# A change to a kernel

A Trainium2 kernel in Tile. Each change is traced through the code before it is run; then its result is given, and at the end why.

## The inputs

From the reference program:

~~~python
D_MODEL = 1024
BATCH = 1
SEQ = 128
DEPTH = 2
DEC_BATCH = 1
DEC_SEQ = 512
PAST_LEN = 128
N_GROUPS = 4
GROUP_W = D_MODEL // N_GROUPS
HEAD_DIM = 64
CONV_CH = GROUP_W
CONV_WIDTH = 3
SGU_W = GROUP_W
SGU_HEADS = SGU_W // HEAD_DIM
CHUNK = 128
MLA_HEADS = 4
MLA_NOPE = 64
MLA_ROPE = 32
MLA_V = GROUP_W // MLA_HEADS
MLA_Q_LORA = D_MODEL // 4
MLA_KV_LORA = D_MODEL // 8
SWA_HEADS = GROUP_W // HEAD_DIM
SWA_KV_HEADS = 2
SWA_GROUP = SWA_HEADS // SWA_KV_HEADS
SWA_WINDOW = 128
SWA_BLOCK = 128
Q_BLOCK = 128
MLP_HIDDEN = 4 * D_MODEL
GRID_W = 64
ROPE_THETA = 10000.0
EPS = 1e-6
N_MOD = 6
IN_COLS = 3 * CONV_CH + 2 * SGU_W + MLA_Q_LORA + MLA_KV_LORA + MLA_ROPE + (SWA_HEADS + 2 * SWA_KV_HEADS) * HEAD_DIM
MLA_SCALE = (MLA_NOPE + MLA_ROPE) ** -0.5
SWA_SCALE = HEAD_DIM ** -0.5
NEG_INF = -1e30
kernel_name = 'hybrid_flow_prefix_step'
~~~

The reference program's inputs, by name, type and shape:

~~~text
x_prompt: float32 [1, 128, 1024]
x_sample: float32 [1, 512, 1024]
cache_mla_ckv: float32 [1, 2, 128, 128]
cache_mla_kpe: float32 [1, 2, 128, 32]
cache_swa_k: float32 [1, 2, 128, 2, 64]
cache_swa_v: float32 [1, 2, 128, 2, 64]
c: float32 [1, 1024]
c_ctx: float32 [1024]
w_ada: float32 [2, 1024, 6144]
b_ada: float32 [2, 6144]
norm1: float32 [2, 1024]
norm2: float32 [2, 1024]
w_in: float32 [2, 1024, 2208]
conv_w: float32 [2, 3, 256]
sgu_norm: float32 [2, 256]
sgu_w: float32 [2, 4, 128, 128]
sgu_b: float32 [2, 4, 128]
mla_q_norm: float32 [2, 256]
mla_w_q_up: float32 [2, 256, 384]
mla_kv_norm: float32 [2, 128]
mla_w_kv_up: float32 [2, 128, 512]
swa_sink: float32 [2, 4]
w_out: float32 [2, 1024, 1024]
mlp_w1: float32 [2, 1024, 4096]
mlp_w2: float32 [2, 4096, 1024]
final_norm: float32 [1024]
~~~

## The kernel

This version passes the check below. Parts that the changes do not touch are left out, as marked.

~~~python
from contextlib import ExitStack
import numpy as np
import concourse.bass as bass
import concourse.tile as tile
from concourse import mybir
from concourse._compat import with_exitstack
from concourse.masks import make_identity
F32 = mybir.dt.float32
F32R = mybir.dt.float32r
BF16 = mybir.dt.bfloat16
AF = mybir.ActivationFunctionType
ALU = mybir.AluOpType
AX = mybir.AxisListType
PSUM = bass.MemoryType.PSUM
D = 1024
KT = 8
LAT = 512
CTX = 128
TOK = LAT + CTX
DEPTH = 2
HID = 4096
EPS = 1e-6
MLA_SCALE = 96 ** -0.5
SWA_SCALE = 0.125
GELU_C = 0.044715
K_FIRST = (0, 1, 2, 3, 6, 7, 4, 5)
K_PAIRS = (0, 4, 1, 5, 2, 6, 3, 7)
NB = 4
C1 = ((1, 1),)
C2 = ((1, 1, 0), (1, 0, 0), (1, 1, 0), (1, 0, 0), (1, 0, 0), (1, 0, 0), (1, 0, 0), (1, 0, 0), (0, 1, 0))
GELU_S = float(np.sqrt(2.0 / np.pi))
HALVES = ((0, 384), (384, 256))
HT = TOK // 2
REGIONS = (((0, 384, 0),), ((384, 128, 0), (512, 128, 1)))
U_SQ, U_SK, U_AC, U_AX, U_AB = 0, 2, 3, 5, 7
U_W1 = 9
U_W2 = 41
N_UNITS = 73
V_BADA, V_N1, V_N2, V_QN, V_CW, V_SB, V_END = 0, 48, 56, 64, 66, 72, 76
R_KV, R_SG, R_SINK, R_END = 0, 128, 384, 388
@with_exitstack
def step_kernel(ctx, tc, xT, wf, wt, wt3, wo1, wo2, wq, wkvs, wada, wnat, wnat2, vec, rows, fnorm, cvec, cache, kpec,
                masks, rope_s, rope_q, rope_k, o_y, o_ckv, o_kpe, o_k, o_v):
    nc = tc.nc
    const = ctx.enter_context(tc.tile_pool(name="const", bufs=1))
    pool_a = ctx.enter_context(tc.tile_pool(name="pa", bufs=12))
    pool_b = ctx.enter_context(tc.tile_pool(name="pb", bufs=6))
    pool_p = ctx.enter_context(tc.tile_pool(name="pp", bufs=5))
    rawp = ctx.enter_context(tc.tile_pool(name="raw", bufs=3))
    hlp = ctx.enter_context(tc.tile_pool(name="hl", bufs=4))
    t2 = ctx.enter_context(tc.tile_pool(name="t2", bufs=3))
    sm = ctx.enter_context(tc.tile_pool(name="sm", bufs=2))
    mm = ctx.enter_context(tc.tile_pool(name="mm", bufs=2, space=PSUM))
    fl = ctx.enter_context(tc.tile_pool(name="fl", bufs=2, space=PSUM))
    s2 = ctx.enter_context(tc.tile_pool(name="s2", bufs=2, space=PSUM))
    phase = {}
    def open_phase(name, **pools):
        phase["stack"] = ExitStack()
        for key, bufs in pools.items():
            phase[key] = phase["stack"].enter_context(
                tc.tile_pool(name=f"{key}_{name}", bufs=bufs, reuse_waits="tile"))
    def close_phase():
        phase.pop("stack").close()
    uid = [0]
    def nm(s):
        uid[0] += 1
        return f"{s}_{uid[0]}"
    turn = [0]
    def bank(s="bk", which=None):
        if which is None:
            which = turn[0]
            turn[0] ^= 1
        return (mm, fl)[which].tile([128, 512], F32, tag=("mm", "fl")[which], name=nm(s))
    def bank2(s="bk2"):
        return s2.tile([128, 2, 512], F32, tag="s2", name=nm(s))
    def ta(shape, s, dt=F32R):
        return pool_a.tile(shape, dt, tag="a", name=nm(s))
    def tb(shape, s, dt=F32R):
        return pool_b.tile(shape, dt, tag="b", name=nm(s))
    def tp(shape, s):
        return pool_p.tile(shape, F32, tag="p", name=nm(s))
    def tt(shape, s, dt=F32R):
        return phase["pt"].tile(shape, dt, tag="t", name=nm(s))
    def pair():
        return [ta([128, 2, TOK], "y") for _ in range(2)]
    def tmp2(shape, s):
        return t2.tile(shape, F32, tag="t2", name=nm(s))
    def f(ap):
        return ap.bitcast(F32)
    x = const.tile([128, KT, TOK], F32, name="x")
    cb = const.tile([128, 2, D], F32, name="cb")
    cs = const.tile([128, 2, KT], F32, name="cs")
    nc.sync.dma_start(out=cs, in_=cvec)
    vecs = []
    for l in range(DEPTH):
        vecs.append(const.tile([128, V_END], F32, name=f"vec{l}"))
# ... lines 97 to 99 left out
    ident = const.tile([128, 128], F32, name="ident")
    make_identity(nc, ident)
    ones = const.tile([128, 1], F32, name="ones")
    nc.vector.memset(ones, 1.0)
    mhalf = const.tile([128, 8], F32, name="mhalf")
    nc.gpsimd.memset(mhalf, -0.5)
    fn = const.tile([128, KT], F32, name="fn")
    def late_consts():
        nc.sync.dma_start(out=vecs[1], in_=vec[1])
        nc.sync.dma_start(out=fn, in_=fnorm)
    ce = const.tile([128, 2, KT], F32, name="ce")
# ... lines 111 to 114 left out
    def broadcast_c():
        for g in range(2):
            for j in range(2):
                ps = bank("cb")
                for i in range(4):
                    k = 4 * j + i
                    nc.tensor.matmul(ps[:, 128 * i:128 * (i + 1)], lhsT=cs[:, g, k:k + 1].to_broadcast([128, 128]),
                                     rhs=ident, start=True, stop=True)
                nc.scalar.copy(cb[:, g, 512 * j:512 * (j + 1)], ps)
    modt = [const.tile([128, 2, 48], F32, name=f"mod{l}") for l in range(DEPTH)]
    mods = [[modt[l][:, g, :] for g in range(2)] for l in range(DEPTH)]
    gains = [[[const.tile([128, KT], F32, name=f"gain{l}{g}{n}") for n in range(2)] for g in range(2)]
             for l in range(DEPTH)]
    def ada_tile(l, ct, pool=None):
        raw = pool([128, D], "adaw", F32) if pool else rawp.tile([128, D], F32, tag="raw", name=nm("adaw"))
        nc.sync.dma_start(out=raw, in_=wada[l, ct])
        junk = bank2("junk").rearrange("p a b -> p (a b)")
        for g in range(2):
            nc.vector.tensor_tensor_reduce(
                out=raw if g else junk, in0=raw, in1=cb[:, g, :], op0=ALU.mult, op1=ALU.add, scale=1.0,
                scalar=vecs[l][:, V_BADA + ct:V_BADA + ct + 1], accum_out=mods[l][g][:, ct:ct + 1])
        v, k = divmod(ct, KT)
        if v in (1, 4):
            gain(l, v // 4, k, 1)
    def gain(l, n, k, w):
        base, c0 = (V_N1, V_N2)[n], (KT, 4 * KT)[n] + k
        for g in range(2):
            nc.vector.scalar_tensor_tensor(
                out=gains[l][g][n][:, k:k + w], in0=mods[l][g][:, c0:c0 + w], scalar=1.0,
                in1=vecs[l][:, base + k:base + k + w], op0=ALU.add, op1=ALU.mult)
    class AdaRows:
        def __init__(self, k0, nk):
            self.k0, self.nk = k0, nk
            self.ps = bank2("adar") if nk == 4 else bank("adar").rearrange("p (v n) -> p v n", v=2)
        def step(self, k, raw):
            w = 128 * self.nk
            for v in range(2):
                nc.tensor.matmul(self.ps[0:2, v, :], lhsT=cs[:, :, k], rhs=raw[:, w * v:w * v + w],
                                 start=(k == 0 and (v == 0 or self.nk == 4)),
                                 stop=(k == KT - 1 and (v == 1 or self.nk == 4)))
# ... lines 155 to 170 left out
    def ada_stream():
        for v in range(2, 6):
            for k in range(KT):
                yield 0, v * KT + k
        for ct in range(48):
            yield 1, ct
    ada_it = ada_stream()
    def ada_steps(n, pool=None):
        for _ in range(n):
            t = next(ada_it, None)
            if t is not None:
                ada_tile(*t, pool)
    def load_unit(src, n=1024):
        raw = rawp.tile([128, 1024], F32, tag="raw", name=nm("raw"))
        nc.sync.dma_start(out=raw[:, :n], in_=src)
        hl = hlp.tile([128, 2, 1024], F32R, tag="hl", name=nm("hl"))
        nc.scalar.copy(hl[:, 0, :n], raw[:, :n])
        nc.vector.tensor_sub(hl[:, 1, :n], raw[:, :n], f(hl[:, 0, :n]))
        return hl
    def transpose(out, src):
        nc.tensor.transpose(out, src, ident)
    def mm3(out, lhs, rhs, start, stop, more=False):
        nc.tensor.matmul(out, lhsT=lhs[0], rhs=rhs[0], start=start, stop=False, skip_group_check=more)
        nc.tensor.matmul(out, lhsT=lhs[0], rhs=rhs[1], start=False, stop=False, skip_group_check=more)
        nc.tensor.matmul(out, lhsT=lhs[1], rhs=rhs[0], start=False, stop=stop, skip_group_check=more)
    def split(h_out, l_out, src):
        nc.scalar.copy(h_out, src)
        nc.vector.tensor_sub(l_out, src, f(h_out))
    class Norm:
        def __init__(self):
            self.rb = None
            self.s = tp([128, TOK], "ss")
        def add(self, k, t0, n):
            if k == 0:
                nc.scalar.activation(self.s[:, t0:t0 + n], x[:, k, t0:t0 + n], AF.Square)
                return
            sq = tmp2([128, 384], "sq")
            nc.scalar.activation(sq[:, :n], x[:, k, t0:t0 + n], AF.Square)
            nc.vector.tensor_add(self.s[:, t0:t0 + n], self.s[:, t0:t0 + n], sq[:, :n])
        def start(self):
            for k in range(KT):
                for t0, n in HALVES:
                    self.add(k, t0, n)
            self.rb = tp([128, TOK], "rbs")
            for half in range(2):
                rb = self.rstd(half)
                t0, n = HALVES[half]
                nc.scalar.copy(self.rb[:, t0:t0 + n], rb[:, :n])
        def rstd(self, half):
            t0, n = HALVES[half]
            nt = n // 128
            two = bank2("rb")
            rb, ps = two[:, 0, :], two[:, 1, :]
            for i in range(nt):
                nc.tensor.matmul(ps[:, i:i + 1], lhsT=self.s[:, t0 + 128 * i:t0 + 128 * (i + 1)],
                                 rhs=ones, start=True, stop=True)
            st = sm.tile([128, 2, 4], F32, tag="nst", name=nm("nst"))
# ... lines 228 to 235 left out
    def first_modulate():
        h = [ta([128, 2, TOK], "h") for _ in range(KT)]
        ar = AdaRows(0, 4)
        norm = Norm()
        broadcast_c()
        norm.start()
        for k in range(KT):
            raw = (tb if k % 2 == 0 or k >= 6 else tt)([128, D], "adan", F32)
            nc.sync.dma_start(out=raw, in_=wnat[k])
            ar.step(k, raw)
        ts = [None] * KT
        for i in range(3):
            two = ta([128, 2, TOK], "xr", F32)
            ts[2 * i], ts[2 * i + 1] = two[:, 0, :], two[:, 1, :]
        ts[6], ts[7] = tp([128, TOK], "xr"), tp([128, TOK], "xr")
        for k in range(KT):
            nc.vector.tensor_mul(ts[k], x[:, k, :], norm.rb)
        ar.finish()
        for k in (6, 7):
            ada_tile(0, k, tb)
            ada_tile(0, KT + k, tb)
        ar = AdaRows(4, 2)
        for k in range(0, KT, 2):
            raw = tb([128, 2, 512], "adan", F32)
            nc.sync.dma_start(out=raw, in_=wnat2[:, k:k + 2, :])
            for i in range(2):
                ar.step(k + i, raw[:, i, :])
        ar.finish()
        for k in K_FIRST:
            t = ts[k]
            for t0, n, g in ((0, LAT, 0), (LAT, CTX, 1)):
                nc.scalar.activation(t[:, t0:t0 + n], t[:, t0:t0 + n], AF.Identity,
                                     scale=gains[0][g][0][:, k:k + 1], bias=mods[0][g][:, k:k + 1])
            nc.scalar.copy(h[k][:, 0, :], t)
            nc.vector.tensor_sub(h[k][:, 1, :], t, f(h[k][:, 0, :]))
        late_consts()
        return h
    class Modulate:
        def __init__(self, norm, l, which):
            self.norm, self.l, self.which, self.sh = norm, l, which, (0, 24)[which]
            self.h, self.rb = [None] * KT, [None] * 2
            self.hf = None
        def step(self, half, k):
            if half == 0:
                self.h[k] = ta([128, 2, TOK], "h")
            if k == 0:
                self.rb[half] = self.norm.rstd(half)
            b0 = HALVES[half][0]
            t = tmp2([128, 384], "mt")
            for t0, n, g in REGIONS[half]:
                o = t0 - b0
                nc.vector.scalar_tensor_tensor(
                    out=t[:, o:o + n], in0=x[:, k, t0:t0 + n], scalar=gains[self.l][g][self.which][:, k:k + 1],
                    in1=self.rb[half][:, o:o + n], op0=ALU.mult, op1=ALU.mult)
            for t0, n, g in REGIONS[half]:
                o = t0 - b0
                shift = mods[self.l][g][:, self.sh + k:self.sh + k + 1]
                hh = self.h[k][:, 0, t0:t0 + n]
                nc.scalar.activation(hh, t[:, o:o + n], AF.Identity, bias=shift)
                if self.hf is not None:
                    nc.scalar.activation(self.hf[k % 4][:, k // 4, t0:t0 + n], t[:, o:o + n], AF.Identity,
                                         bias=shift)
                nc.vector.scalar_tensor_tensor(
                    out=self.h[k][:, 1, t0:t0 + n], in0=t[:, o:o + n], scalar=shift,
                    in1=f(hh), op0=ALU.add, op1=ALU.subtract)
    class Final:
        def __init__(self, norm):
            self.norm, self.rb, self.h = norm, [None] * 2, None
        def step(self, half, k):
            t0, n = HALVES[half]
            if k == 0:
                self.rb[half] = self.norm.rstd(half)
            if k % 2 == 0:
                self.y = ta([128, 2, 384], "yo", F32)
            nc.vector.scalar_tensor_tensor(out=self.y[:, k % 2, :n], in0=x[:, k, t0:t0 + n], scalar=fn[:, k:k + 1],
                                           in1=self.rb[half][:, :n], op0=ALU.mult, op1=ALU.mult)
            if k % 2:
                (nc.sync if k % 4 == 1 else nc.scalar).dma_start(out=o_y[:, k - 1:k + 1, t0:t0 + n],
                                                                 in_=self.y[:, :, :n])
    class Blocks(Modulate):
        def keep(self):
            self.hf = [cb.rearrange("p a b -> p (a b)")[:, :2 * TOK].rearrange("p (a b) -> p a b", a=2)]
            self.hf += [tb([128, 2, TOK], "hf", F32) for _ in range(3)]
        def sums(self, s):
            if s == 0:
                self.op = {k: [None] * 4 for k in ("b11", "b21", "b22", "t1", "t2", "t3", "t4")}
            op = self.op
            if s % 2 == 0:
                t3 = phase["me"].tile([128, 2, 2, HT], F32R, tag="t3", bufs=1, name=nm("t3")) if s else \
                    tb([128, 2, 2, HT], "t3")
                for k, two in (("t2", ta([128, 2, 2, HT], "t2")), ("t3", t3), ("t1", ta([128, 2, 2, HT], "t1"))):
                    op[k][s], op[k][s + 1] = two[:, 0], two[:, 1]
            h1, h2 = self.h[s], self.h[4 + s]
            op["b11"][s], op["b21"][s], op["b22"][s] = h1[:, :, :HT], h2[:, :, :HT], h2[:, :, HT:]
            op["t4"][s] = h1[:, :, HT:]
            fx = self.hf[s]
            b11, b12, b21, b22 = fx[:, 0, :HT], fx[:, 0, HT:], fx[:, 1, :HT], fx[:, 1, HT:]
            t3, t2_ = tmp2([128, HT], "t3"), tmp2([128, HT], "t2")
            nc.vector.tensor_sub(t3, b12, b22)
            nc.vector.tensor_sub(b12, b11, b12)
            nc.vector.tensor_add(t2_, b22, b12)
            nc.vector.tensor_sub(b21, b21, t2_)
            for k, src in (("t2", t2_), ("t3", t3), ("t1", b12), ("t4", b21)):
                split(op[k][s][:, 0, :], op[k][s][:, 1, :], src)
    def act(h, k, t0, n):
        return h[k][:, 0, t0:t0 + n], h[k][:, 1, t0:t0 + n]
    def gate_add(ps, m, half, l, gate, norm):
        b0 = HALVES[half][0]
        for t0, n, g in REGIONS[half]:
            nc.vector.scalar_tensor_tensor(
                out=x[:, m, t0:t0 + n], in0=ps[:, t0 - b0:t0 - b0 + n],
                scalar=mods[l][g][:, gate + m:gate + m + 1], in1=x[:, m, t0:t0 + n],
                op0=ALU.mult, op1=ALU.add)
        if norm is not None:
            norm.add(m, *HALVES[half])
    def layer(l, h, next_norm, nxt):
        vl = vecs[l]
        lay = phase["lay"]
        wide = tt([128, 768], "wide", F32)
        nc.sync.dma_start(out=wide, in_=masks)
        msk = lay.tile([128, 768], BF16, tag="msk", name=nm("msk"))
        nc.vector.tensor_copy(msk, wide)
        row = lay.tile([128, R_END], F32, tag="row", name=nm("row"))
        nc.sync.dma_start(out=row, in_=rows[l].partition_broadcast(128))
        nsink = lay.tile([128, 4], F32, tag="nsink", name=nm("nsink"))
        nc.vector.tensor_scalar_mul(nsink, row[:, R_SINK:R_SINK + 4], -1.0)
        sink = row[:, R_SINK:R_SINK + 4]
        def tm_block(srcs, kn, cols, evac):
            seq = (0, 1, 3, 2) if l == 0 else (0, 1, 2, 3)
            us = {i: load_unit(srcs[i], kn * cols) for i in seq}
            ks = [i * kn + k for i in seq for k in range(kn)]
            if l == 0:
                ada_steps(4, tt)
            for tiles in ((0, 1, 2), (3, 4)):
                if len(tiles) == 3:
                    pss = {t: bank("tm") for t in tiles}
                else:
                    two = bank2("tm")
                    pss = {t: two[:, i, :] for i, t in enumerate(tiles)}
                for i in seq:
                    u = us[i]
                    for t in tiles:
                        for k in range(kn):
# ... lines 379 to 384 left out
        st = lay.tile([128, 3, 8], F32, tag="st", name=nm("st"))
        rstd = lay.tile([128, 3, 8], F32, tag="rstd", name=nm("rstd"))
        def tm_rstd(kind, tiles, width, pre=1.0):
            a, b = tiles[0], tiles[-1] + 1
            nc.vector.tensor_scalar(out=st[:, kind, a:b], in0=st[:, kind, a:b], scalar1=pre / width,
                                    scalar2=EPS, op0=ALU.mult, op1=ALU.add)
            nc.gpsimd.tensor_tensor(out=rstd[:, kind, a:b], in0=st[:, kind, a:b], in1=mhalf[:, a:b], op=ALU.pow)
        def sumsq(kind, t, src):
            junk = tmp2([128, 256], "junk")
            nc.scalar.activation(junk[:, :src.shape[-1]], src, AF.Square, accum_out=st[:, kind, t:t + 1])
# ... lines 395 to 425 left out
        def gelu2(out, ps):
            a = tmp2([128, 256], "ga")
            nc.scalar.activation(a, ps, AF.Square)
            nc.vector.scalar_tensor_tensor(out=a, in0=a, scalar=1.0 / GELU_C, in1=ps, op0=ALU.add, op1=ALU.mult)
            nc.scalar.activation(a, a, AF.Tanh, scale=GELU_S * GELU_C)
            nc.vector.scalar_tensor_tensor(out=out, in0=a, scalar=1.0, in1=ps, op0=ALU.add, op1=ALU.mult)
# ... lines 432 to 446 left out
        kl = lay.tile([128, 2, TOK], F32R, tag="kx", name=nm("kl")) if stacked else None
        HN = (slice(0, 64), slice(64, 128))
        def split_k(o, n, src):
            if not stacked:
                split(kw[:, 0, o:o + n], kw[:, 1, o:o + n], src)
                return
            for i in range(2):
                nc.scalar.copy(kw[HN[i], i, o:o + n], src[HN[i]])
                nc.vector.tensor_sub(kl[HN[i], i, o:o + n], src[HN[i]], f(kw[HN[i], i, o:o + n]))
        def both_halves():
            for t in (kw, kl) if stacked else ():
                for i in range(2):
                    nc.gpsimd.dma_start(out=t[HN[1 - i], i, :], in_=t[HN[i], i, :])
        def split_q(q, src):
            if not stacked:
                split(q[:, 0, 0:LAT], q[:, 1, 0:LAT], src)
                return
            for i in range(2):
                nc.scalar.copy(q[HN[i], i, 0:LAT], src[HN[i]])
                nc.vector.tensor_sub(q[HN[1 - i], i, 0:LAT], src[HN[i]], f(q[HN[i], i, 0:LAT]))
        vw = tb([128, 5, 2, 2, 64], "vw")
        vctx = lay.tile([128, 128], F32, tag="vctx", name=nm("vctx"))
# ... lines 469 to 490 left out
        tm_block([wt3[l, i] for i in range(4)], 2, 288, evac_q)
        ws = load_unit(wkvs[l, :, 512:1024], 512)
        wsH, wsL = (ws[:, s, 0:512].rearrange("p (h q) -> p h q", h=4) for s in range(2))
        for hd in range(4):
            if hd % 2 == 0:
                two = bank2("sgu")
            ps = two[:, hd % 2, :]
            d0 = 64 * hd
            mm3(ps[:, :320], (wsH[:, hd, :], wsL[:, hd, :]),
                (vhl[0][:, :, d0:d0 + 64], vhl[1][:, :, d0:d0 + 64]), True, True)
            nc.vector.scalar_tensor_tensor(
                out=u_t[:, :, d0:d0 + 64], in0=ps[:, :320].rearrange("p (t d) -> p t d", t=5),
                scalar=vl[:, V_SB + hd:V_SB + hd + 1], in1=u_t[:, :, d0:d0 + 64],
                op0=ALU.add, op1=ALU.mult)
        fillers = [wf[l, U_SK], wf[l, U_SQ], wf[l, U_SQ + 1]]
        fillers += [wf[l, un + c] for c in range(2) for un in (U_AC, U_AX, U_AB)] + [wo1[l, m] for m in range(8)]
        loaded = []
        def next_unit():
            while fillers and len(loaded) < 2:
                src = fillers.pop(0)
                loaded.append(load_unit(src, src.shape[-1]))
            return loaded.pop(0)
        def fm_tile():
# ... lines 514 to 523 left out
            if l == 0:
                ada_steps(1)
            return out
        def run(gen):
            for _ in gen:
                pass
# ... lines 530 to 534 left out
        xc = lay.tile([128, 3, 128], F32, tag="xc", name=nm("xc"))
# ... lines 536 to 557 left out
        def sgu_fm():
            for c in range(2):
                for t0, n in HALVES:
                    ps = bank("sgut", 1)
                    for i in range(n // 128):
                        transpose(ps[:, 128 * i:128 * (i + 1)], u_t[:, t0 // 128 + i, 128 * c:128 * (c + 1)])
                    yield
                    nc.scalar.activation(y_sgu[c][:, 0, t0:t0 + n], ps[:, :n], AF.Copy, scale=0.5)
                    nc.vector.scalar_tensor_tensor(
                        out=y_sgu[c][:, 1, t0:t0 + n], in0=ps[:, :n], scalar=0.5,
                        in1=f(y_sgu[c][:, 0, t0:t0 + n]), op0=ALU.mult, op1=ALU.subtract)
        y_conv = pair()
        cbuf = [None] * 4
        def conv_c(c):
            pc = yield from fm_tile()
            t, y = tt([128, TOK], "ct", F32), tp([128, TOK], "cy")
            cbuf[2 * c], cbuf[2 * c + 1] = t, y
            for (t0, n), ps in zip(HALVES, pc):
                nc.scalar.copy(t[:, t0:t0 + n], ps[:, :n])
        def conv_x(c):
            t, y = cbuf[2 * c], cbuf[2 * c + 1]
            px = yield from fm_tile()
            for (t0, n), ps in zip(HALVES, px):
                nc.vector.tensor_mul(t[:, t0:t0 + n], t[:, t0:t0 + n], ps[:, :n])
            w = vl[:, V_CW + 3 * c:V_CW + 3 * c + 3]
            nc.scalar.activation(y, t, AF.Copy, scale=w[:, 1:2])
            for a, b in ((0, LAT), (LAT, TOK)):
                nc.vector.scalar_tensor_tensor(out=y[:, a + 1:b], in0=t[:, a:b - 1], scalar=w[:, 0:1],
                                               in1=y[:, a + 1:b], op0=ALU.mult, op1=ALU.add)
                nc.vector.scalar_tensor_tensor(out=y[:, a:b - 1], in0=t[:, a + 1:b], scalar=w[:, 2:3],
                                               in1=y[:, a:b - 1], op0=ALU.mult, op1=ALU.add)
        def conv_b(c):
            y = cbuf[2 * c + 1]
            pb = yield from fm_tile()
            for (t0, n), ps in zip(HALVES, pb):
                nc.vector.tensor_mul(y[:, t0:t0 + n], y[:, t0:t0 + n], ps[:, :n])
            split(y_conv[c][:, 0, :], y_conv[c][:, 1, :], y)
        y_swa = pair()
        RNG = ((0, 3), (0, 4), (1, 4), (2, 3))
        MSK = (384, 128, 128, 0)
        ORDER = ((0, 1, 2, 3), (2, 3, 4, 1))
        def finish(pv, dst, kt, r0, q0, n):
            yt = tmp2([128, 256], "yt")
            r = slice(r0, r0 + 64)
            nc.scalar.copy(yt[0:64, :n], pv[64:128, :n])
            nc.vector.tensor_add(yt[r, :n], pv[0:64, :n], yt[0:64, :n])
            split(dst[kt][r, 0, q0:q0 + n], dst[kt][r, 1, q0:q0 + n], yt[r, :n])
        PS, PTS = {}, {}
        def swa_front(i):
            hq, hf = divmod(i, 2)
            n, g = divmod(hq, 2)
            r = slice(64 * n, 64 * n + 64)
            S = bank2("S")
            P = PS[i] = [tp([128, 512], "P") for _ in range(2)]
            a = sm.tile([128, 4, 2], F32, tag="as", name=nm("as"))
            for j in range(2):
                c = 2 * hf + j
                k0, kn = RNG[c]
                w = 128 * kn
                if stacked:
                    for t in (kw, kl):
                        nc.tensor.matmul(S[:, j, :w], lhsT=qw[g][:, n, 128 * c:128 * c + 128],
                                         rhs=t[:, n, 128 * k0:128 * k0 + w], start=t is kw, stop=t is kl)
                    continue
                mm3(S[:, j, :w], (qw[g][r, 0, 128 * c:128 * c + 128], qw[g][r, 1, 128 * c:128 * c + 128]),
                    (kw[r, 0, 128 * k0:128 * k0 + w], kw[r, 1, 128 * k0:128 * k0 + w]), True, True)
            for j in range(2):
                c = 2 * hf + j
                w = 128 * RNG[c][1]
                nc.vector.tensor_tensor_reduce(
# ... lines 628 to 637 left out
        def swa_back(i):
            hq, hf = divmod(i, 2)
            n, g = divmod(hq, 2)
            P = PS.pop(i)
            PT = [tt([128, 2, 2, 256], "PT") for _ in range(2)]
            kts = ORDER[hf]
            for b in range(2):
                ps = bank("pt", 0)
                for i in range(2):
                    kt = kts[2 * b + i]
                    js = [j for j in range(2) if 0 <= kt - RNG[2 * hf + j][0] < RNG[2 * hf + j][1]]
                    for jj, j in enumerate(js):
                        lk = kt - RNG[2 * hf + j][0]
                        transpose(ps[:, 256 * i + 128 * jj:256 * i + 128 * jj + 128],
                                  P[j][:, 128 * lk:128 * lk + 128])
# ... lines 653 to 657 left out
            seq = [(0, 0), (1, 0), (0, 1), (1, 1), (0, 3), (1, 3), (1, 2), (0, 2)]
            for z, (s, i) in enumerate(seq):
                kt = kts[i]
                q0, qn = (0, 256) if i < 3 else ((128, 128) if hf == 0 else (0, 128))
                lhs = vw[:, kt, n, :, :].rearrange("p s d -> p (s d)") if s == 0 else vw[:, kt, n, 0, :]
                nc.tensor.matmul(pv[0:128 if s == 0 else 64, q0:q0 + qn], lhsT=lhs, rhs=PT[i // 2][:, s, i % 2, :qn],
                                 start=(z == 0), stop=(z == len(seq) - 1))
            finish(pv, y_swa, n, 64 * g, 256 * hf, 256)
        def ctx_softmax(S, P, snk):
            a = sm.tile([128, 4, 4], F32, tag="ac", name=nm("ac"))
# ... lines 668 to 685 left out
        def ctx_transpose(P):
            ps = bank("ptc", 0)
            for i in range(4):
                transpose(ps[:, 128 * i:128 * i + 128], P[:, i, :])
            nc.scalar.copy(P.rearrange("p a b -> p (a b)"), ps)
        def swa_ctx_front():
            S2 = bank2("sc")
            S = [S2[:, i // 2, 128 * (i % 2):128 * (i % 2) + 128] for i in range(4)]
            for hq in range(4):
                n, g = divmod(hq, 2)
                r = slice(64 * n, 64 * n + 64)
                nc.tensor.matmul(S[hq], lhsT=xc[r, g, :], rhs=xc[r, 2, :], start=True, stop=True)
            P = PS["ctx"] = tt([128, 4, 128], "pc", F32)
            ctx_softmax(S, P, True)
            yield
        def swa_ctx_back():
            P = PS.pop("ctx")
            ctx_transpose(P)
            yield
            pv = bank("pvc", 0).rearrange("p (n q) -> p n q", n=4)
            for hq in range(4):
                n, g = divmod(hq, 2)
                nc.tensor.matmul(pv[64 * g:64 * g + 64, n, :], lhsT=vctx[:, 64 * n:64 * n + 64],
                                 rhs=P[:, hq, :], start=True, stop=True)
            for n in range(2):
                split(y_swa[n][:, 0, LAT:], y_swa[n][:, 1, LAT:], pv[:, n, :])
        def out_tile(m, half, parts, nrm):
            t0, n = HALVES[half]
            ps = bank("out", 1)
            for i, (k, u, c0) in enumerate(parts):
                mm3(ps[:, :n], (u[:, 0, c0:c0 + 128], u[:, 1, c0:c0 + 128]), act(ys, k, t0, n),
                    i == 0, i == len(parts) - 1)
            gate_add(ps, m, half, l, 16, nrm)
        def parts1(u):
            return [(k, u, 128 * k) for k in range(6)]
        def out1(m):
            parts = parts1(next_unit())
            out_tile(m, 0, parts, None)
            if m < NB:
                yield
                out_tile(m, 1, parts, None)
            if l == 0 and m < 3:
                ada_steps(1)
        up = {}
        cqT = [ta([128, 2, TOK], "cqT") for _ in range(2)]
        def mla_cq():
            for c in range(2):
                for t0, n in HALVES:
                    ps = bank("cqt", 0)
                    for i in range(n // 128):
                        transpose(ps[:, 128 * i:128 * (i + 1)], cq[:, t0 // 128 + i, 128 * c:128 * (c + 1)])
                    g = vl[:, V_QN + c:V_QN + c + 1]
                    nc.scalar.activation(cqT[c][:, 0, t0:t0 + n], ps[:, :n], AF.Copy, scale=g)
                    nc.vector.scalar_tensor_tensor(
                        out=cqT[c][:, 1, t0:t0 + n], in0=ps[:, :n], scalar=g, in1=f(cqT[c][:, 0, t0:t0 + n]),
                        op0=ALU.mult, op1=ALU.subtract)
                    yield
        ckvT = ta([128, 2, TOK], "ckvT")
        ckx = lay.tile([128, 2, 128], F32R, tag="ckx", name=nm("ckx"))
        qx = lay.tile([128, 4, 128], F32, tag="qx", name=nm("qx"))
        vm = [ta([128, 5, 2, 2, 64], "vm") for _ in range(2)]
        vmx = lay.tile([128, 256], F32, tag="vmx", name=nm("vmx"))
        kk = [tb([128, 2, TOK], "kk") for _ in range(2)]
        NOPE = (slice(0, 64), slice(64, 128))
        ROPE = (slice(64, 128), slice(0, 64))
# ... lines 751 to 831 left out
        def mla_front(i):
            hd, hf = divmod(i, 2)
            ke, qq = kk[hd % 2], qqs[hd]
            P = PS[i] = [tp([128, TOK], "Pm") for _ in range(2)]
            a = sm.tile([128, 4, 2], F32, tag="as", name=nm("as"))
            for j in range(2):
                c = 2 * hf + j
                S = bank2("S")
                for z in range(2):
# ... lines 841 to 849 left out
        def mla_back(i):
            hd, hf = divmod(i, 2)
            P = PS.pop(i)
            PT = [tt([128, 2, 2, 256], "PTm") for _ in range(3)]
# ... lines 854 to 866 left out
            seq = [(s, kt) for kt in range(4) for s in range(2)] + [(1, 4), (0, 4)]
            for z, (s, kt) in enumerate(seq):
                v = vm[hd // 2][:, kt, hd % 2]
                lhs = v.rearrange("p s d -> p (s d)") if s == 0 else v[:, 0, :]
                nc.tensor.matmul(pv[0:128 if s == 0 else 64, 0:256], lhsT=lhs, rhs=PT[kt // 2][:, s, kt % 2, :],
                                 start=(z == 0), stop=(z == len(seq) - 1))
            finish(pv, y_mla, hd // 2, 64 * (hd % 2), 256 * hf, 256)
        def mla_ctx_front():
            S = bank2("sc")[:, 0, :].rearrange("p (h k) -> p h k", h=4)
            for hd in range(4):
                nc.tensor.matmul(S[:, hd, :], lhsT=qx[:, hd, :], rhs=kx[:, hd, :], start=True, stop=True)
            P = PS["ctx"] = tp([128, 4, 128], "pc")
            ctx_softmax(S, P, False)
            yield
        def mla_ctx_back():
            P = PS.pop("ctx")
            ctx_transpose(P)
            yield
            pv = bank("pvc", 0).rearrange("p (n q) -> p n q", n=4)
            for hd in range(4):
                r0 = 64 * (hd % 2)
                nc.tensor.matmul(pv[r0:r0 + 64, hd // 2, :], lhsT=vmx[:, 64 * hd:64 * hd + 64],
                                 rhs=P[:, hd, :], start=True, stop=True)
            for n in range(2):
                split(y_mla[n][:, 0, LAT:], y_mla[n][:, 1, LAT:], pv[:, n, :])
        qqs = [None] * 4
        def q_pair(pair):
            for i in range(2):
                qqs[2 * pair + i] = (tb if pair == 0 else ta)([128, 2, LAT], "qq")
            yield from mla_q(pair, qqs[2 * pair:2 * pair + 2])
        y_mla = []
        def side():
            yield from qk(1)
            yield
            for c in range(2):
                yield from conv_c(c)
                yield
                yield from conv_x(c)
                yield
                yield from conv_b(c)
                yield
            yield from sgu_fm()
        def pairs(fronts, backs, fill, counts):
            run(fronts[0])
            for i, back in enumerate(backs):
                if i + 1 < len(fronts):
                    run(fronts[i + 1])
                n = counts[i % len(counts)]
                for z in range(len(n)):
                    for _ in range(n[z]):
                        next(fill, None)
                    next(back, None)
                run(back)
        def load_up():
            up["kv"] = load_unit(wkvs[l, :, 0:512], 512)
            up["q"] = load_unit(wq[l])
        run(qk(2))
        run(qk(0))
# ... lines 925 to 929 left out
        rk2 = lay.tile([128, 2 * TOK], F32, tag="kx", name=nm("kx"))
# ... lines 931 to 938 left out
        def side2():
            for m in range(8):
                yield from out1(m)
                yield
        def second():
            run(mla_k(1))
            run(q_pair(1))
            yield from mla_front(4)
# ... lines 947 to 950 left out
        norm2 = Norm()
        blocks = l == DEPTH - 1
        mod = Blocks(norm2, l, 1)
        uo = [load_unit(wo2[l, i]) for i in range(2)]
        def parts2(m):
            return [(6 + k, uo[m // 4], 512 * k + 128 * (m % 4)) for k in range(2)]
        def out2(m, half, parts):
            out_tile(m, half, parts, norm2)
        for m in range(8):
            out2(m, 0, parts2(m))
        for m in range(NB):
            out2(m, 1, parts2(m))
        done = 0
        for m in range(NB, 8):
            out2(m, 1, parts1(load_unit(wo1[l, m], 768)) + parts2(m))
            while m > NB and done * (7 - NB) < 6 * (m - NB):
                if done == 0 and blocks:
                    mod.keep()
                mod.step(0, K_PAIRS[done])
                done += 1
        mod.step(0, K_PAIRS[6])
        mod.step(0, K_PAIRS[7])
        close_phase()
        if blocks:
            open_phase(f"mlp{l}", me=1)
        me = phase.get("me")
        class Pair:
            def __init__(self, p, u=None):
                self.p = p
                pool = (lambda: me.tile([128, 2, TOK], F32R, tag="u", bufs=2, name=nm("u"))) if p % 3 == 0 \
                    else (lambda: tb([128, 2, TOK], "u"))
                self.u = u or [pool(), pool()]
                self.r, self.q = [None] * 2, [None] * 2
            def plain(self, us, i, half, tail=None):
                t0, n = HALVES[half]
                ps = bank("w1")
                u, ui = us[i], self.u[i]
                for z, k in enumerate(K_PAIRS):
                    mm3(ps[:, :n], (u[:, 0, 128 * k:128 * (k + 1)], u[:, 1, 128 * k:128 * (k + 1)]),
                        act(mod.h, k, t0, n), z == 0, z == KT - 1)
                r, q = tp([128, 384], "rr")[:, :n], tp([128, 384], "rq")[:, :n]
                hh = ui[:, 0, t0:t0 + n]
                nc.scalar.activation(r, ps[:, :n], AF.Relu)
                nc.scalar.activation(hh, r, AF.Square)
                nc.scalar.activation(q, r, AF.Square)
                nc.vector.tensor_sub(ui[:, 1, t0:t0 + n], q, f(hh))
            def load(self):
                self.raw = []
                for i in range(2):
                    raw = rawp.tile([128, 2, 512], F32, tag="raw", name=nm("raw"))
                    nc.sync.dma_start(out=raw, in_=wf[l, U_W1 + 2 * self.p + i].rearrange("p (a b) -> p a b", a=2))
                    self.raw.append(raw)
            def hl(self, src, n=2):
                t = hlp.tile([128, 2, 2, 512], F32R, tag="hl", name=nm("hl"))
                split(t[:, 0, :n], t[:, 1, :n], src)
                return t
            def w1(self):
                self.wa = self.hl(self.raw[0])
            def w2(self):
                r1, r2 = self.raw
                s23 = me.tile([128, 2, 512], F32, tag="s", bufs=2, name=nm("s"))
                s14 = me.tile([128, 2, 512], F32, tag="s", bufs=2, name=nm("s"))
                nc.vector.tensor_add(s14[:, 0], r2[:, 0], r2[:, 1])
                nc.vector.tensor_add(s23[:, 0], r1[:, 0], s14[:, 0])
                nc.vector.tensor_add(s23[:, 1], r1[:, 0], r2[:, 0])
                nc.vector.tensor_add(s14[:, 1], r1[:, 1], s23[:, 0])
                self.ws23 = self.hl(s23)
                self.ws14 = self.hl(s14)
                self.w22 = self.hl(r2[:, 1:2], 1)
            def mul(self, ps, w, i, op, start):
                for s in range(4):
                    c = slice(128 * s, 128 * s + 128)
                    b = mod.op[op][s]
                    mm3(ps, (w[:, 0, i, c], w[:, 1, i, c]), (b[:, 0, :], b[:, 1, :]), start and s == 0, s == 3,
                        not start)
            def first(self):
                self.a = bank("qa")[:, :HT]
                self.mul(self.a, self.wa, 0, "b11", True)
                self.q1 = me.tile([128, HT], F32, tag="q1", bufs=1, name=nm("q1"))
                nc.scalar.copy(self.q1, self.a)
            def second(self):
                self.mul(self.a, self.wa, 1, "b21", False)
                self.r[0] = tp([128, TOK], "rr")
                nc.scalar.activation(self.r[0][:, :HT], self.a, AF.Relu)
            def square(self, i):
                r, u = self.r[i], self.u[i]
                nc.scalar.activation(u[:, 0, :], r, AF.Square)
                nc.scalar.activation(r, r, AF.Square)
                nc.vector.tensor_sub(u[:, 1, :], r, f(u[:, 0, :]))
            def rest(self):
                bv = bank("qb")[:, :HT]
                cd = bank2("qcd")
                c, d = cd[:, 0, :HT], cd[:, 1, :HT]
                self.mul(bv, self.ws23, 0, "t2", True)
                v, w = tmp2([128, HT], "V"), tmp2([128, HT], "W")
                nc.vector.tensor_sub(v, bv, self.q1)
                self.mul(c, self.ws23, 1, "t3", True)
# ... lines 1048 to 1051 left out
                self.r[1] = r1
                nc.vector.tensor_sub(r1[:, HT:], w, d)
                self.mul(c, self.w22, 0, "t4", False)
                nc.vector.tensor_add(r1[:, :HT], c, v)
                nc.scalar.activation(r1, r1, AF.Relu)
                self.square(1)
                self.mul(d, self.ws14, 1, "b22", False)
                nc.vector.tensor_sub(r0[:, HT:], d, v)
                nc.scalar.activation(r0[:, HT:], r0[:, HT:], AF.Relu)
                self.square(0)
        def full(p):
            x_ = Pair(p)
            x_.load()
            x_.w1()
            x_.w2()
            x_.first()
            x_.rest()
            return x_.u
        def two_plain(j):
            get = ta if j % 2 == 0 else tb
            two = [Pair(2 * j + i, [get([128, 2, TOK], "u") for _ in range(2)]) for i in range(2)]
            for i in range(4):
                w = load_unit(wf[l, U_W1 + 4 * j + i])
                for half in range(2):
                    two[i // 2].plain([w, w], i % 2, half)
                if l == 0:
                    ada_steps((2, 2, 2, 1)[i] if j == 1 else 1)
            return two[0].u + two[1].u
        def mlp2_tile(ut, u, m, half, nrm):
            t0, n = HALVES[half]
            ps = bank("w2")
            for k in range(4):
                c0 = 256 * k + 128 * (m % 2)
                mm3(ps[:, :n], (u[:, 0, c0:c0 + 128], u[:, 1, c0:c0 + 128]), act(ut, k, t0, n), k == 0, k == 3)
            gate_add(ps, m, half, l, 40, nrm)
        def mlp2(j, ut, first=None):
            if j < 7:
                for i in range(4):
                    u = first if i == 0 and first else load_unit(wf[l, U_W2 + 4 * j + i])
                    for m in (2 * i, 2 * i + 1):
                        for half in range(2):
                            mlp2_tile(ut, u, m, half, None)
                    if l == 0:
                        ada_steps(1)
            else:
                us = [load_unit(wf[l, U_W2 + 4 * j + i]) for i in range(4)]
                for m in range(8):
                    mlp2_tile(ut, us[m // 2], m, 0, next_norm)
                for m in range(8):
                    mlp2_tile(ut, us[m // 2], m, 1, next_norm)
                    if m >= 2:
                        nxt.step(0, m - 2)
                for half, k in ((0, 6), (0, 7)) + tuple((1, k) for k in range(KT)):
                    nxt.step(half, k)
        head = [Pair(p, None if blocks else [ta([128, 2, TOK], "u") for _ in range(2)]) for p in range(2)]
        ws = [load_unit(wf[l, U_W1 + i]) for i in range(4)]
        for half in range(2):
            for i in range(4):
                head[i // 2].plain(ws[2 * (i // 2):2 * (i // 2) + 2], i % 2, half)
                if half == 0 and i == 0:
                    for k in K_PAIRS:
                        mod.step(1, k)
        us = head[0].u + head[1].u
        if blocks:
            first = load_unit(wf[l, U_W2])
            for s in range(4):
                mod.sums(s)
            mlp2(0, us, first)
            us = full(2) + full(3)
            for j in range(1, 8):
                if j < 7:
                    nxt_us = full(2 * j + 2)
                mlp2(j, us)
                if j < 7:
                    us = nxt_us + full(2 * j + 3)
            close_phase()
            del phase["me"]
        else:
            for j in range(8):
                cur = us
                if j < 7:
                    us = two_plain(j + 1)
                mlp2(j, cur)
    open_phase("mix0", lay=1, pt=3)
    h = first_modulate()
    for l in range(DEPTH):
        if l:
            open_phase(f"mix{l}", lay=1, pt=3)
        norm = Norm()
        nxt = Modulate(norm, l + 1, 0) if l + 1 < DEPTH else Final(norm)
        layer(l, h, norm, nxt)
        h = nxt.h
def _rope(dim):
    rows = LAT // 64
    row = np.repeat(np.arange(rows, dtype=np.float32), 64)
    col = np.tile(np.arange(64, dtype=np.float32), rows)
    half = dim // 2
    inv = (np.float32(10000.0) ** (-np.arange(0, half, 2, dtype=np.float32) / np.float32(half))).astype(np.float32)
    ar, ac = row[:, None] * inv[None], col[:, None] * inv[None]
    ang = np.concatenate([ar, ar, ac, ac], axis=-1)
    sign = np.ones(dim, np.float32)
    q = dim // 4
    sign[0:q] = -1
    sign[2 * q:3 * q] = -1
    return np.cos(ang).astype(np.float32), (np.sin(ang) * sign).astype(np.float32)
def _fm(v):
    return np.swapaxes(v.reshape(v.shape[:-1] + (-1, 128)), -1, -2)
def _units(w, kts, cols):
    return w.reshape(kts, 128, cols).transpose(1, 0, 2).reshape(128, kts * cols)
def _pack(inp):
# ... lines 1162 to 1166 left out
    ab, ac, ax, u, v, cq, ckv, kpe, sq, sk, sv = np.split(
        w_in, np.cumsum([256, 256, 256, 256, 256, 256, 128, 32, 256, 128]), axis=-1)
    wf = np.empty((DEPTH, N_UNITS, 128, 1024), np.float32)
    wt = np.empty((DEPTH, 2, 4, 128, 768), np.float32)
    wt3 = np.empty((DEPTH, 4, 128, 576), np.float32)
# ... lines 1172 to 1175 left out
    for l in range(DEPTH):
        s4 = sq[l].reshape(D, 2, 2, 64)
        for g in range(2):
            wf[l, U_SQ + g] = _units(s4[:, :, g, :].reshape(D, 128), KT, 128)
        wf[l, U_SK] = _units(sk[l], KT, 128)
        for i in range(2):
            s = slice(128 * i, 128 * i + 128)
            wf[l, U_AC + i] = _units(ac[l][:, s], KT, 128)
            wf[l, U_AX + i] = _units(ax[l][:, s], KT, 128)
            wf[l, U_AB + i] = _units(ab[l][:, s], KT, 128)
        w = inp["w_out"][l]
        w = np.concatenate([w[0:512], w[768:1024], w[512:768]])
# ... lines 1188 to 1191 left out
        for m in range(32):
            wf[l, U_W1 + m] = _units(inp["mlp_w1"][l][:, 128 * m:128 * m + 128], KT, 128)
        for j in range(8):
            for i in range(4):
                wf[l, U_W2 + 4 * j + i] = _units(
                    inp["mlp_w2"][l][512 * j:512 * j + 512, 256 * i:256 * i + 256], 4, 256)
        b0 = np.concatenate([u[l], ckv[l]], axis=-1)
# ... lines 1199 to 1213 left out
        wkvs[l, :, 512:] = inp["sgu_w"][l].transpose(2, 0, 1).reshape(128, 512)
    a["wo1"], a["wo2"], a["wf"], a["wt"], a["wt3"], a["wq"], a["wkvs"] = wo1, wo2, wf, wt, wt3, wq, wkvs
    wa = inp["w_ada"][0].reshape(KT, 128, 6, D)
    a["wnat"] = c(wa[:, :, 0:2, 0:512].reshape(KT, 128, D))
# ... lines 1218 to 1230 left out
    a["kpec"] = c(np.tile(inp["cache_mla_kpe"][0].transpose(0, 2, 1), (1, 4, 1)))
# ... lines 1232 to 1248 left out
_ORDER = ["xT", "wf", "wt", "wt3", "wo1", "wo2", "wq", "wkvs", "wada", "wnat", "wnat2", "vec", "rows", "fnorm", "cvec", "cache", "kpec",
          "masks", "rope_s", "rope_q", "rope_k"]
_OUTS = [(128, KT, TOK), (DEPTH, 128, 128), (DEPTH, 128, 32), (DEPTH, 128, 128), (DEPTH, 128, 128)]
def kernel(**inputs):
# ... lines 1253 to 1257 left out
    for name in _ORDER:
        arr = packed[name]
        arrays[f"in_{name}"] = arr
        args.append(nc.dram_tensor(f"in_{name}", arr.shape, mybir.dt.from_np(arr.dtype), kind="ExternalInput").ap())
    for i, shape in enumerate(_OUTS):
        args.append(nc.dram_tensor(f"out_{i}", shape, F32, kind="ExternalOutput").ap())
# ... lines 1264 to 1272 left out
~~~

## The check

Each version is built for the chip and then run in the instruction-level simulator with its race detector on. The run must end, and the outputs must be finite and agree with the reference within bounds. A version can fail by a data race, a semaphore race, a deadlock, NaN or inf, wrong values, a read of memory that it has not written, or a refusal by the build. The simulator fills memory that was never written with NaN and refuses most reads of bytes that still belong to an earlier tile. Tile gives a tile its slot at its first write; tiles of one tag take their slots in the order in which the code first writes them, while other ready work may be reordered; a deadlock over slots is found when the kernel is built.

## Change 1, to the kernel above

~~~diff
--- before.py
+++ after.py
@@ -328,8 +328,14 @@
             h1, h2 = self.h[s], self.h[4 + s]
             op["b11"][s], op["b21"][s], op["b22"][s] = h1[:, :, :HT], h2[:, :, :HT], h2[:, :, HT:]
             op["t4"][s] = h1[:, :, HT:]
-            fx = self.hf[s]
-            b11, b12, b21, b22 = fx[:, 0, :HT], fx[:, 0, HT:], fx[:, 1, :HT], fx[:, 1, HT:]
+            if self.hf is None:
+                two = hlp.tile([128, 2, TOK], F32, tag="hl", name=nm("hf"))
+                fx = [two[:, z, :] for z in range(2)]
+                for z, hz in enumerate((h1, h2)):
+                    nc.vector.tensor_add(fx[z], f(hz[:, 0, :]), f(hz[:, 1, :]))
+            else:
+                fx = [self.hf[s][:, z, :] for z in range(2)]
+            b11, b12, b21, b22 = fx[0][:, :HT], fx[0][:, HT:], fx[1][:, :HT], fx[1][:, HT:]
             t3, t2_ = tmp2([128, HT], "t3"), tmp2([128, HT], "t2")
             nc.vector.tensor_sub(t3, b12, b22)
             nc.vector.tensor_sub(b12, b11, b12)
@@ -971,13 +977,13 @@
         mod.step(0, K_PAIRS[6])
         mod.step(0, K_PAIRS[7])
         close_phase()
-        if blocks:
-            open_phase(f"mlp{l}", me=1)
-        me = phase.get("me")
+        open_phase(f"mlp{l}", me=1)
+        me = phase["me"]
+        J0 = 1 if blocks else 6
         class Pair:
             def __init__(self, p, u=None):
                 self.p = p
-                pool = (lambda: me.tile([128, 2, TOK], F32R, tag="u", bufs=2, name=nm("u"))) if p % 3 == 0 \
+                pool = (lambda: me.tile([128, 2, TOK], F32R, tag="u", bufs=2, name=nm("u"))) if (p - J0 + 1) % 3 == 0 \
                     else (lambda: tb([128, 2, TOK], "u"))
                 self.u = u or [pool(), pool()]
                 self.r, self.q = [None] * 2, [None] * 2
@@ -1074,8 +1080,7 @@
                 w = load_unit(wf[l, U_W1 + 4 * j + i])
                 for half in range(2):
                     two[i // 2].plain([w, w], i % 2, half)
-                if l == 0:
-                    ada_steps((2, 2, 2, 1)[i] if j == 1 else 1)
+                ada_steps((2, 2, 2, 1)[i] if j == 1 else (2, 1, 1, 1)[i])
             return two[0].u + two[1].u
         def mlp2_tile(ut, u, m, half, nrm):
             t0, n = HALVES[half]
@@ -1092,7 +1097,7 @@
                         for half in range(2):
                             mlp2_tile(ut, u, m, half, None)
                     if l == 0:
-                        ada_steps(1)
+                        ada_steps((2, 1, 2, 1)[i] if j < J0 - 1 else 0)
             else:
                 us = [load_unit(wf[l, U_W2 + 4 * j + i]) for i in range(4)]
                 for m in range(8):
@@ -1112,26 +1117,23 @@
                     for k in K_PAIRS:
                         mod.step(1, k)
         us = head[0].u + head[1].u
-        if blocks:
-            first = load_unit(wf[l, U_W2])
-            for s in range(4):
-                mod.sums(s)
-            mlp2(0, us, first)
-            us = full(2) + full(3)
-            for j in range(1, 8):
-                if j < 7:
-                    nxt_us = full(2 * j + 2)
-                mlp2(j, us)
-                if j < 7:
-                    us = nxt_us + full(2 * j + 3)
-            close_phase()
-            del phase["me"]
-        else:
-            for j in range(8):
-                cur = us
-                if j < 7:
-                    us = two_plain(j + 1)
-                mlp2(j, cur)
+        for j in range(J0 - 1):
+            cur = us
+            us = two_plain(j + 1)
+            mlp2(j, cur)
+        first = load_unit(wf[l, U_W2 + 4 * (J0 - 1)])
+        for s in range(4):
+            mod.sums(s)
+        mlp2(J0 - 1, us, first)
+        us = full(2 * J0) + full(2 * J0 + 1)
+        for j in range(J0, 8):
+            if j < 7:
+                nxt_us = full(2 * j + 2)
+            mlp2(j, us)
+            if j < 7:
+                us = nxt_us + full(2 * j + 3)
+        close_phase()
+        del phase["me"]
     open_phase("mix0", lay=1, pt=3)
     h = first_modulate()
     for l in range(DEPTH):
~~~

### Trace

1. The hunks, in order.
 - `sums`: with `self.hf is None`, a [128, 2, TOK] F32 tile of tag "hl" receives hi+lo of `h1` and `h2`. Otherwise `fx` is two views of `self.hf[s]`.
 - Phase: `open_phase(f"mlp{l}", me=1)` now runs for both layers. `J0` is 1 or 6, and the me-pool test becomes `(p - J0 + 1) % 3`.
 - `two_plain`: the ada counts become (2,2,2,1) for j=1 and (2,1,1,1) otherwise, with no layer test.
 - `mlp2`: the counts become (2,1,2,1) for j < J0-1, else 0.
 - Driver: one path for both layers, of J0-1 plain trips, then `sums`, then `full`. Tags touched are a, b, p, raw, hl, t2, u, t3, s, q1, and PSUM mm, fl, s2.

2. Layer 1 through the new driver. J0=1, so `range(0)` is empty, `first` comes from U_W2+0, then `sums`, `mlp2(0)`, `full(2)+full(3)`, and j=1..7. `(p-1+1)%3` equals p%3. `keep` has set `hf`, so `fx[0][:, :HT]` is the same bytes as the old `fx[:, 0, :HT]`. The sequence is identical to the removed branch.

3. Layer 0: which pair goes with which W2 rows? `head` holds pairs 0,1. Trips j=0..4 build `two_plain(1..5)` (pairs 2..11) and consume `mlp2(0..4)`. Then `mlp2(5, us, first)` uses pairs 10,11 with `first` from U_W2+20, which is unit 4*5+0. `full(12)+full(13)` feeds `mlp2(6)`. `full(14)` is traced before that call and `full(15)` after it, and both feed `mlp2(7)`. No pair is skipped or repeated.

4. Is `mod` able to run `sums` in layer 0? `mod = Blocks(norm2, l, 1)` is unconditional. `keep` is guarded by `blocks`, so `hf` stays None from `Modulate.__init__`, and the new branch is taken. `op` is created at s==0.

5. Who writes the bytes of `fx`? `mod.step(0,k)` and `mod.step(1,k)` for all eight k write both halves of `h[k]`, columns 0..383 and 384..639, in hi and lo. The step-1 calls sit in the head loop, before `sums`. The two `tensor_add`s fill all 640 columns of both z before b11..b22 are read. Operands are SBUF F32 views through `f(...)`, starting at partition 0. Hi plus lo reconstructs the value that the two F32R planes carry, which is what `plain` multiplies, so values do not shift materially.

6. `split(op["t4"]...)` overwrites `h1[:, :, HT:]`. Does a later reader still need the old columns? The last plain read of `mod.h` is `two_plain(5)`, traced before `sums`; `mlp2` reads only `ut`. After that only `mul` reads h, through `mod.op`. The new adds read h1 before the split and Tile orders write after read. This closes.

7. Tag a (12 slots) at `sums`. `mod.h` holds 8. `get = ta if j % 2 == 0` puts `two_plain(4)` in a; its readers end in `mlp2(4)`, traced before `sums`. `two_plain(5)` is in b. `sums` takes t2 and t1 at s=0 and again at s=2: 4 tiles. 8+4=12 fits exactly. The next claim is `nxt.step(0, 0)` in `mlp2(7)`, with 8 new h tiles. All 12 are last read by `full(15)`, traced earlier, so slots return.

8. Tag b (6 slots). `two_plain(5)` has 4, and t3 of s=0 makes 5. `full(12)` takes the sixth and one that `mlp2(5)` releases, already traced. `full(13)` takes two more: t3+4=5. `full(14)`: (14-5)%3=0, so it uses me "u" with 2 bufs. `full(15)` takes the free slot and one from `mlp2(6)`, traced before it. For 12, 13 and 15 the test gives 2, 0 and 1?

9. Those residues need care: J0=6 makes the expression p-5. 12 gives 7%3=1, 13 gives 8%3=2, 14 gives 9%3=0, 15 gives 10%3=1. So only 14 goes to me and step 8's assignment holds, not the residues in its closing question.

10. Tag hl (4 slots, 8192 bytes; the new tile is 2*640*4=5120). `first` holds one while four hf tiles pass through three. hf of s=3 needs the release of hf of s=0, whose last readers are the `split` calls of s=0, traced earlier on Scalar and Vector. Could slots be a strict ring, making hf 3 wait for `first`? The allocator takes from a pool of free slots; also `uo[1]` outlives units 4, 5 and 6 of `wo1` and is read together with unit 7, which a ring of four could not serve. No cycle.

11. Ada stream: 32 tiles of layer 0 plus 48 of layer 1 = 80. Before the MLP, `tm_block` gives 4 each. `tm_block` and `fm_tile` are partly left out, but `wt` has two blocks and `wt3` one (12), nine units in `fillers` precede the `wo1` entries for `fm_tile` (9), and `out1` gives 3: 24. New MLP: 7+4*5=27 from `two_plain(1..5)` and 5*6=30 from `mlp2(0..4)`, so 24+57=81. The old total was 24+31+28=83. Both reach 80.

12. Are they in time? Gate columns 40..47 are stream indices 24..31. `two_plain(1)` brings the count to 31, so columns up to 46 exist before `mlp2(0)`; the two steps after i=0 write column 47, before m=7 reads it. Layer 1's 48 tiles end in `mlp2(4)`, before `nxt.step` in `mlp2(7)`. `ada_it` then yields None, which `if t is not None` covers. `cb` is read no more before layer 1's `keep` overwrites it.

13. Space and phase lifetime. me holds u 2*5120, t3 5120, s 2*4096 and q1 1280 = 24832 bytes, beside the same permanent pools as layer 1's mlp phase, with mix0 closed first. Layer 1 already builds with that set, so the peak does not grow. `close_phase()` follows `mlp2(7)`, then mix1 opens with `reuse_waits="tile"`; nothing traced in mlp0 uses `tt` or `lay`, as MLP ada calls pass no pool. `del phase["me"]` runs once per open.

14. PSUM and the remaining pools in layer 0's `full`. One `bank` for a, the next for bv (alternating mm and fl, whatever the parity of `turn`), and one `bank2`: within two slots each. Ada's `junk` no longer falls among them. `rest` is partly left out and unchanged. `full` takes 4 hl tiles, all released by its own `mul` calls before the next pair needs them, and `first` is gone by `mlp2(5)`. raw: two per `load`, of three. q1 with one buf is released by the subtraction into `v`. p: r[0] and r[1] per pair, while `norm2.s` is dead and `next_norm.s` takes its slot only at `mlp2(7)`.

15. Weights: `_pack` writes U_W1 and U_W2 for each l with the same layout, so `raw[:, a]` splits K tiles 0..3 and 4..7 for layer 0 as well, matching h[s] and h[4+s].

16. No fault is found. The riskiest new access is the hi+lo tile in tag hl while `first` is held and `h1` is overwritten; the earlier `split` reads release the slots, and `two_plain(5)` being traced before `sums` protects h. The tightest count is tag a at exactly 12, closed by `mlp2(4)` preceding `sums`. The forecast is a pass, with residual doubt over the left-out lines of `rest` and `tm_block`.

Verdict before the run: it passes the check (chance of passing: 87 in 100).

### Result

The version passed the check.

## Why change 1 passed

A near version read memory that it had not written, or went out of bounds:

~~~text
RuntimeError: Attempt to read data for sbuf tensor mod1_115 (id: 17) accessed memory that's uninitialized
~~~

From that version to this one:

~~~diff
--- before.py
+++ after.py
@@ -1098,5 +1098,5 @@
                             mlp2_tile(ut, u, m, half, None)
                     if l == 0:
-                        ada_steps((2, 1, 1, 1)[i] if j < J0 - 1 else 0)
+                        ada_steps((2, 1, 2, 1)[i] if j < J0 - 1 else 0)
             else:
                 us = [load_unit(wf[l, U_W2 + 4 * j + i]) for i in range(4)]
~~~

Extending the fast `full` path to layer 0 cuts the trips that call `ada_steps`. The stream holds 32 tiles for layer 0 and 48 for layer 1, 80 in all, and each layer needs every one of its own. The rule comes from the code: `ada_it` advances only where a call pulls it, and a missing pull leaves a `modt[1]` column unwritten.

Before the MLP 24 tiles are pulled (12 + 9 + 3, partly inferred from left-out lines). `two_plain(1..5)` adds 7 + 4*5 = 27. The passing line, `ada_steps((2, 1, 2, 1)[i] if j < J0 - 1 else 0)`, adds 6 in each of `mlp2(0..4)`, 30 in all. The total is 81, so the stream ends inside `mlp2(4)`.

The near version's `(2, 1, 1, 1)` adds 25, giving 76. The last tile written is then layer 1's column 43, and columns 44 to 47 stay empty. Its simulator message names `mod1_115` as uninitialized. The reader is likely layer 1's `gate_add(ps, m, half, l, 40, nrm)` at m = 4 to 7; the message names no instruction.

The kernel before the change was protected by seven trips of each kind: 24 + 31 + 28 = 83. The near version has not run on a chip.

The trace in hindsight. The forecast was right. Step 11 decided it: 24 + 57 = 81 against 80 holds on recount, and step 12's end of the stream in `mlp2(4)` holds too.

Step 8's "gives 2, 0 and 1" is false: 12, 13 and 15 give 1, 2 and 1, as step 9 corrects. Step 12's "the two steps after i=0 write column 47" is loose: the first writes column 47, the second layer 1's column 0.

Step 11's 24 rested partly on left-out lines (`tm_block` and `fm_tile` calls). The two runs bracket it: one version falls short with 52 more, the other suffices with 57, so the earlier count lies between 23 and 27. The pass also settles, for the simulator, the doubt over `rest` and the hl slots. Step 16 ranked the hl tile as riskiest; the near version failed on the count instead.

To carry over. When a change replaces loop trips that also pull a shared generator, recount the pulls on the new path against the full stream, and check that each item is written before its reader.
